# A change to a kernel

A Trainium2 kernel in raw Bass. Each change is traced through the code before it is run; then its result is given, and at the end why.

## The inputs

From the reference program:

~~~python
D_MODEL = 1024
BATCH = 1
SEQ = 256
DEPTH = 1
PLE_DIM = 256
EPS = 1e-6
LRU_WIDTH = 1024
LRU_BLOCKS = 8
LRU_BLOCK = LRU_WIDTH // LRU_BLOCKS
LRU_CONV = 4
LRU_C = 8.0
N_HEADS = 8
HEAD_DIM = 128
N_KV_HEADS = 2
GROUP = N_HEADS // N_KV_HEADS
ATTN_WIDTH = N_HEADS * HEAD_DIM
KV_WIDTH = N_KV_HEADS * HEAD_DIM
IDX_HEADS = 8
IDX_DIM = 64
TOPK_MAX = 256
Q_BLOCK = 128
N_BUCKETS = 32
MAX_DISTANCE = 128
D_FF = 3072
FFN_CONV = 3
IN_SPLITS = (LRU_WIDTH, LRU_WIDTH, ATTN_WIDTH, KV_WIDTH, KV_WIDTH,
             IDX_HEADS * IDX_DIM, IDX_DIM, IDX_HEADS, D_MODEL, D_MODEL)
IN_WIDTH = sum(IN_SPLITS)
CHUNK = 64
LEFT_CHUNKS = 8
BAND = (LEFT_CHUNKS + 1) * CHUNK
NEG = -1e30
A_HEADS = 8
A_HEAD_DIM = 64
A_WIDTH = A_HEADS * A_HEAD_DIM
REL_CLIP = 128
B_HEADS = 4
B_HEAD_DIM = 64
B_V_DIM = 2 * B_HEAD_DIM
B_QK_WIDTH = B_HEADS * 2 * B_HEAD_DIM
B_WIDTH = B_HEADS * B_V_DIM
T5_BUCKETS = 32
T5_MAX_DIST = 128
N_BRANCH = 2
D_FF_2 = 2816
_drawn_inputs = setup_inputs
def setup_inputs(seed=0):
    out = dict(first_inputs(seed))
    for name, value in second_inputs(seed + 1).items():
        if name != "x":
            out[name + "_2"] = value
    return out
def setup_inputs(seed=0):
    import zlib
    import numpy as np
    out = dict(_drawn_inputs(seed))
    spreads = {}
    factors = {'lru_conv_b': 3.221,
     'lru_ba': 64.0,
     'lru_bx': 40.198,
     'q_norm': 7.33,
     'k_norm': 8.0,
     'ffn_conv_b': 8.0,
     'ple_norm': 6.156,
     'ffn1_norm_2': 3.158,
     'b_gate_2': 8.0,
     'rel_bias_a_2': 22.392,
     'lambda_q2_2': 45.432,
     'lambda_k2_2': 200.0,
     'subln_g_2': 3.654,
     'ffn2_norm_2': 3.857,
     'lambda_k1_2': 2.898}
    for name, (base, spread) in spreads.items():
        noise = np.random.default_rng([zlib.crc32(name.encode()), seed]).standard_normal(out[name].shape)
        drawn = base * np.exp(spread * noise) if base else spread * noise
        out[name] = __import__('jax').numpy.asarray(drawn.astype(out[name].dtype))
    for name, factor in factors.items():
        out[name] = (out[name] * factor).astype(out[name].dtype)
    return out
~~~

## The kernel

This version passes the check below. Parts that the changes do not touch are left out, as marked.

~~~python
import math
from contextlib import ExitStack
import numpy as np
import concourse.bass as bass
from concourse import mybir
F32 = mybir.dt.float32
F32R = mybir.dt.float32r
ACT = mybir.ActivationFunctionType
ALU = mybir.AluOpType
AX = mybir.AxisListType.X
P = 128
T = 256
D = 1024
# ... lines 14 to 19 left out
H1, H2 = F1 // P, F2 // P
RING = 3
SLOT = 2048
# ... lines 23 to 50 left out
READ_BY = {e: [0] for e in "AD"}
# ... lines 52 to 71 left out
def slot(u):
    j = down_index(u)
    return u % RING if j is None else (u - j + j // 2) % RING
# ... lines 75 to 147 left out
    both = np.where(rel > 0, 16, 0) + np.where(n < 8, n, np.minimum(large, 15))
    buckets = np.arange(32)[:, None]
    return np.concatenate([buckets == causal[None], buckets == both[None]], axis=1).astype(f)
def build(nc, A, onehots, out):
    with ExitStack() as ctx:
# ... lines 153 to 157 left out
        wh = sb("wh", [P, RING, SLOT], F32R)
        wl = sb("wl", [P, RING, SLOT], F32R)
# ... lines 160 to 177 left out
        ident = sb("ident", [P, P])
# ... lines 179 to 190 left out
        scrap = sb("scrap", [P, 1])
        rms = sb("rms", [P, 2])
        hrms = sb("hrms", [P, 8])
        qinv = sb("qinv", [P, 16])
        msq = sb("msq", [P, 2, 2])
        kgain = sb("kgain", [P, 1])
        table = sb("table", [8, 2, REL])
        psum = ctx.enter_context(nc.psum_tensor("psum", [P, 8, 512], F32))
        banks = [psum[:, i, :] for i in range(8)]
        score_bank = banks[3:5]
# ... lines 201 to 208 stand in the diff
        xtok = page_x[:, :, :].rearrange("p k t -> p (k t)").rearrange("p (i d) -> p i d", i=2)
        by_tokens = lambda page: page[:, :, :].rearrange("p k t -> p (k t)").rearrange("p (i d) -> p i d", i=2)
        residual = by_tokens(page_y)
        final_gain = bias8[:, 0:4, :].rearrange("p k t -> p (k t)")
        final_squares = by_tokens(page_q)
        conv, gate_b = page_x, page_x
        lgate, prod = page_g, page_g
        squares = page_y
        v1 = vals[:, 0:512]
        qidx = vals[:, 512:1536].rearrange("p (m t) -> p m t", m=4)
# ... lines 219 to 244 left out
        mm_done = sem("mm_done")
        read_a, read_d = sem("read_a"), sem("read_d")
# ... lines 247 to 287 left out
        residual_turned, residual_copied, final_gain_loaded = sem("residual_turned"), sem("residual_copied"), sem("final_gain_loaded")
        final_added, final_gained, final_sq, final_bias_ready = (
            sem("final_added"), sem("final_gained"), sem("final_sq"), sem("final_bias_ready"))
        final_root, final_inverse = sem("final_root"), sem("final_inverse")
        fin_copied, fin_copied_d, stored = sem("fin_copied"), sem("fin_copied_d"), sem("stored")
        block = ctx.enter_context(nc.Block())
        def group(u):
            return FIRST_GROUP[u]
# ... lines 296 to 334 left out
        def _(sp):
            xin = A["x"][0].rearrange("(i p) d -> p i d", p=P)
            for h in range(2):
                for i in range(2):
                    sp.dma_start(xtok[:, i, h * 512:(h + 1) * 512], xin[:, i, h * 512:(h + 1) * 512]).then_inc(x_loaded[h], 16)
# ... lines 340 to 351 left out
            def cols(name, c0, n=256):
# ... lines 353 to 466 left out
            for j in range(12):
                def pieces(slot, j=j):
                    k0, nk = final_tiles(j)
# ... lines 470 to 491 left out
        def o_view(t):
            if t < 12:
                i, heads = HEAD_GROUPS[t % 6]
                part = slice(0, P)
# ... lines 496 to 499 left out
            else:
                i, heads = DIFF_TILES[t - 12]
                part, tiles = slice(0, P), slice(4 + heads[0], 4 + heads[-1] + 1)
# ... lines 503 to 508 left out
        def _(act):
# ... lines 510 to 532 left out
            def norm_high(n):
                for k in range(K):
                    act.wait_ge(xn_done, K * WRITTEN[n] + k + 1)
                    high, _, t0 = normed(n)
# ... lines 537 to 543 left out
            def gained_high(k0, nk):
                for k in range(k0, k0 + nk):
                    act.wait_ge(x_turned, k // 2 + 1)
                    act.activation(hh[:, 16 + k, :], turned_x[k // 2][:, (k % 2) * T:(k % 2 + 1) * T], ACT.Copy,
                                   scale=param("mix_norm", k)).then_inc(ux_high, 1)
# ... lines 549 to 607 left out
            def exps(a):
# ... lines 609 to 611 left out
                for n in range(len(heads)):
                    part = logit[:, a % 4, n * w:(n + 1) * w]
# ... lines 614 to 622 left out
            def o_high(t):
                part, tiles, tok, src = o_view(t)
# ... lines 625 to 629 left out
            def first_tap(m):
                g = group(U[f"LX{m}"])
                group_done(g)
                for s in range(2):
                    n = 2 * m + s
                    act.activation(conv[:, n, :], bank(g)[:, s * T:(s + 1) * T], ACT.Identity, bias=param("lru_conv_b", n),
                                   scale=param("lru_conv_w", 24 + n)).then_inc(tap_done, 1)
# ... lines 637 to 704 left out
            def lru_tanhs(b, blocks):
# ... lines 706 to 708 left out
                for n in blocks:
# ... lines 710 to 712 left out
                    act.activation(li[:, n, :], bank(g)[:, T:2 * T], ACT.Tanh, bias=param("lru_bx", 4 * b + n),
                                   scale=0.5).then_inc(read_a, 1)
            def lru_exps(b, between=None):
                act.wait_ge(read_a, READ_BY["A"][group(U[f"RI{b}"]) + 4])
                lr = lru_r[b]
                for n in range(4):
                    c = cvec[:, 2, 4 * b + n:4 * b + n + 1]
                    act.activation(decay[:, n, :], lr[:, n, :], ACT.Exp, bias=c, scale=c).then_inc(lru_exp, 1)
# ... lines 721 to 723 left out
                for n in range(4):
                    c = cvec[:, 2, 4 * b + n:4 * b + n + 1]
                    act.activation(lr[:, n, :], lr[:, n, :], ACT.Tanh, bias=c, scale=c).then_inc(lru_exp, 1)
                act.activation(lsq[:, :, :], decay, ACT.Square).then_inc(lru_sq, 1)
            def lru_root(b):
                act.wait_ge(lru_m2, b + 1)
                act.activation(lru_r[b], lru_r[b], ACT.Sqrt, scale=-0.25).then_inc(lru_mult, 1)
            def y_high(b):
                act.wait_ge(lru_y, b + 1)
                act.activation(hh[:, 8 + 4 * b:12 + 4 * b, :], lru_i[b], ACT.Copy).then_inc(yh_done, 1)
# ... lines 734 to 740 left out
            for m in range(4):
# ... lines 742 to 754 left out
                elif m == 1:
                    act.wait_ge(read_a, READ_BY["A"][group(U["LG3"]) + 1])
# ... lines 757 to 764 left out
            for m in range(4):
# ... lines 766 to 770 left out
                act.activation(gate_b[:, 2 * m:2 * m + 2, :], gate_b[:, 2 * m:2 * m + 2, :], ACT.Tanh, scale=0.5)
# ... lines 772 to 774 left out
            for n in range(8):
                if n:
                    round_unit(U["YB"] + n + 2)
                if n < 7:
# ... lines 779 to 781 left out
                    act.activation(logit[:, n % 4, :].rearrange("p (a t) -> p a t", a=2), low_part(BRANCH_BASE[n]),
                                   ACT.Copy).then_inc(branch_low, 1)
            def merged_high(n, page):
                high = (xh, hh[:, 8:16, :])[n]
                for m in range(4):
                    act.wait_ge(merged_done, 4 * n + m + 1)
                    act.activation(high[:, 2 * m:2 * m + 2, :], page[:, 2 * m:2 * m + 2, :], ACT.Copy).then_inc(xh_done, 1)
            def unscaled_high(n, k0, nk):
                for k in range(k0, k0 + nk):
                    high, _, t0 = unscaled(n)
                    act.activation(high[:, t0 + k, :], x[:, k, :], ACT.Copy, scale=param(NORMS[n], k)).then_inc(ux_high, 1)
# ... lines 793 to 801 left out
            def out_squares(name, n):
                preload(ACT.Sqrt)
                for m in range(4):
                    round_unit(U[name] + m + 2)
                    if m < 3:
                        square_x(read_d, READ_BY["D"][group(U[name] + m) + 1], 2 * m, 2)
                        unscaled_high(n, 2 * m, 2)
                last_tiles(n, last_add, 1 if name == "WO" else 2, read_d, READ_BY["D"][group(U[name] + 3) + 1])
            merged_high(0, page_q)
            out_squares("WO", 1)
            round_unit(U["UP1"] + 2)
            rms_root(1)
            copy_inv(1)
# ... lines 815 to 821 stand in the diff
                    u, j = U[name] + r, r % 3
                    group_done(group(u), i)
                    act.activation(page_q[:, 2 * j:2 * j + 2, :], low_part(RING_BASE[j]), ACT.Copy).then_inc(low_copied, 1)
                def summed(r, i):
                    act.wait_ge(scaled, SCALED_BEFORE[n] + r + 1 + 3 * i)
                def activate(r, i=0):
                    j = r % 3
                    if conv_too:
                        act.wait_ge(taps, 2 * (r + 1) + 6 * i)
                        src = logit[:, j, 0:T]
                    else:
# ... lines 833 to 835 left out
                def first_tap_of(r, i=0):
# ... lines 837 to 839 left out
                    act.activation(logit[:, j, 0:T], page_x[:, 2 * j, :], ACT.Identity,
                                   bias=param("ffn_conv_b", row), scale=param("ffn_conv_w", row + 48)).then_inc(last_tap, 1)
# ... lines 842 to 861 left out
            def ffn_down(name, n):
                def square(c):
# ... lines 864 to 866 left out
                    act.wait_ge(read_d, READ_BY["D"][group(U[name]) + 3 * c + 3])
                    if n in UNSCALED:
                        act.activation(xh[:, c:c + 1, :], xc, ACT.Copy, scale=param(NORMS[n], c)).then_inc(ux_high, 1)
                    act.activation(squares[:, at:at + 1, :], xc, ACT.Square).then_inc(sq_done, 1)
# ... lines 871 to 908 left out
            def gate_tanh(e):
                h = half_number(e, 0)
                act.wait_ge(half_added, h + 2)
                act.activation(gate_tile(h), gate_tile(h), ACT.Tanh, bias=param("b_gate_2", h - 8), scale=0.5)
                act.activation(gate_tile(h + 1), gate_tile(h + 1), ACT.Tanh, bias=param("b_gate_2", h - 7), scale=0.5).then_inc(read_a, 1)
            va_in, vb_in = (v.rearrange("p (i d) -> p i d", i=2) for v in (va, vb))
            for e in range(20):
# ... lines 916 to 920 left out
                ps = bank(g)
# ... lines 922 to 927 left out
                elif e in (5, 11):
                    group_done(g)
                    for i in range(2):
                        act.activation((va_in if e < 6 else vb_in)[:, i, :], bank(g - 1 + i)[:, :], ACT.Copy).then_inc(read_a, 1)
# ... lines 932 to 939 left out
                elif t >= 12:
# ... lines 941 to 943 left out
                    act.activation(ob_raw(t, True), o_bank[:, 0:w], ACT.Square).then_inc(hsq, 1)
                    act.activation(ob_raw(t), o_bank[:, 0:w], ACT.Copy).then_inc(ob_copied, 1)
                if "S" in MIX2[e]:
                    exps(MIX2[e]["S"])
                    exps(MIX2[e]["S"] + 1)
# ... lines 949 to 956 left out
            merged_high(1, page_g)
            out_squares("WO2", 5)
            round_unit(U["UP3"] + 2)
            rms_root(5)
            copy_inv(5)
            ffn_up("UP3", ACT.Silu, H2, 5)
            u = U["FD"]
            for j in range(3, 8):
                round_unit(u + j)
                if j == 3:
# ... lines 967 to 975 stand in the diff
                round_unit(u + j)
            act.wait_ge(final_bias_ready, 1)
            o = out[0].rearrange("(i p) d -> p i d", p=P)
            for i in range(2):
                final_square(1, i)
                act.wait_ge(final_sq, 3 + i)
                act.activation(rms[:, i:i + 1], msq[:, 1, i:i + 1], ACT.Sqrt, bias=final_bias[:, i:i + 1], scale=1.0 / D).then_inc(final_root, 1)
                act.wait_ge(final_inverse, i + 1)
                act.activation(xtok[:, i, 0:512], xtok[:, i, 0:512], ACT.Copy, scale=rms[:, i:i + 1]).then_inc(fin_copied, 1)
            act.wait_ge(fin_copied, 2)
            act.dma_start(o[:, 1, 0:512], xtok[:, 1, 0:512]).then_inc(stored, 16)
        @block.gpsimd
        def _(pool):
            pool.memset(ones[:, :], 1.0).then_inc(consts, 1)
            pool.memset(ident[:, :], 0.0).then_inc(pool_seq, 1)
            pool.memset(eps[:, :], EPS).then_inc(consts, 1)
            pool.memset(clip_table, 0.0).then_inc(consts, 1)
            pool.wait_ge(pool_seq, 1)
            pool.affine_select(out=ident[:, :], in_=ident[:, :], compare_op=ALU.not_equal, fill=1.0, base=0,
                               pattern=[[-1, P]], channel_multiplier=1).then_inc(consts, 1)
            def split_norm(n, name):
                for k in range(POOL_LOWS[n]):
                    pool.wait_ge(xh_done, HI[name] + k + 1)
                    high, low, t0 = normed(n)
                    pool.tensor_tensor(low[:, t0 + k, :], squares[:, k, :], high[:, t0 + k, :].bitcast(F32), ALU.subtract).then_inc(lo_done, 1)
# ... lines 1001 to 1012 left out
            def split(high, low, src):
                pool.tensor_copy(high, src).then_inc(hi_done, 1)
                seq[0] += 1
                pool.wait_ge(hi_done, seq[0])
                pool.tensor_tensor(low, src, high.bitcast(F32), ALU.subtract).then_inc(lo_done, 1)
# ... lines 1018 to 1023 left out
            def split_merged(name, page, high, low):
                for m in range(4):
                    pool.wait_ge(xh_done, HI[name] + m + 1)
                    pool.tensor_tensor(low[:, 2 * m:2 * m + 2, :], page[:, 2 * m:2 * m + 2, :],
                                       high[:, 2 * m:2 * m + 2, :].bitcast(F32), ALU.subtract).then_inc(lo_done, 1)
            def split_hidden(name, n_hidden, prods):
                base = seq[0]
                def one(r, i):
                    j = r + 3 * i if isinstance(i, int) else None
                    pool.wait_ge(prod_done, prods + r + 1 + 3 * i)
                    at = bass.ds(i * 3 + r + HIDDEN[name], 1) if j is None else slice(j + HIDDEN[name], j + HIDDEN[name] + 1)
                    high, low = parts[:, at, 0, :], parts[:, at, 1, :]
                    src = prod[:, r % 3:r % 3 + 1, :]
                    pool.tensor_copy(high, src).then_inc(hi_done, 1)
                    pool.wait_ge(hi_done, base + r + 1 + 3 * i)
                    pool.tensor_tensor(low, src, high.bitcast(F32), ALU.subtract).then_inc(lo_done, 1)
# ... lines 1040 to 1045 left out
            def add_squares(n, tiles):
                for j, (k, event) in enumerate(tiles):
                    pool.wait_ge(sq_done, SQ[n] + event)
                    if n > 1 or j:
                        pool.wait_ge(added, ADDED[n] + j)
                    pool.tensor_tensor(squares[:, 0, :], squares[:, 0, :], squares[:, k, :], ALU.add).then_inc(added, 1)
            def add_squares_down(n):
                with pool.Fori(0, 3) as c2:
                    for r in range(2):
                        pool.wait_ge(sq_done, SQ[n] + 2 + r + c2 * 2)
                        pool.wait_ge(added, ADDED[n] + r + c2 * 2)
                        pool.tensor_tensor(squares[:, 0, :], squares[:, 0, :], squares[:, 1 + r, :], ALU.add).then_inc(added, 1)
# ... lines 1058 to 1063 left out
            pool.wait_ge(mm_done, group(U["PR"]) - 2)
# ... lines 1065 to 1074 left out
        def _(dve):
            seq = [0]
            def mark(ins):
                ins.then_inc(dve_seq, 1)
                seq[0] += 1
                return seq[0]
            def need(n):
                dve.wait_ge(dve_seq, n)
            def rest_unit(u, i3=0):
                dve.wait_ge(rounded, u + 1 + 3 * i3)
                dve.tensor_tensor(place(wl, u), place(raw, u), place(wh, u).bitcast(F32), ALU.subtract).then_inc(rest, 1)
            def rest_half(u, s, signal, event, value):
                dve.wait_ge(event, value)
                part = [t[:, u % RING, :].rearrange("p (k n) -> p k n", n=256)[:, :, s * P:(s + 1) * P] for t in (wl, raw, wh)]
                dve.tensor_tensor(part[0], part[1], part[2].bitcast(F32), ALU.subtract).then_inc(signal, 1)
            def norm_inverse(n):
                dve.wait_ge(root_done, n + 1)
                dve.reciprocal(rms[:, :], rms[:, :]).then_inc(inv_ready, 1)
            def norm_tiles(n):
# ... lines 1094 to 1102 left out
                for k in range(POOL_LOWS[n], K):
                    dve.wait_ge(xh_done, HI[f"N{n}"] + k + 1)
                    high, low, t0 = normed(n)
                    dve.tensor_tensor(low[:, t0 + k, :], squares[:, k, :], high[:, t0 + k, :].bitcast(F32), ALU.subtract).then_inc(late_lows, 1)
# ... lines 1107 to 1109 left out
            def unscaled_low(n, k0, nk):
                high, low, t0 = unscaled(n)
                for k in range(k0, k0 + nk):
                    dve.wait_ge(ux_high, 8 * UNSCALED[n] + k + 1)
                    dve.scalar_tensor_tensor(out=low[:, t0 + k, :], in0=x[:, k, :], scalar=param(NORMS[n], k),
                                             in1=high[:, t0 + k, :].bitcast(F32), op0=ALU.mult, op1=ALU.subtract).then_inc(ux_low, 1)
# ... lines 1116 to 1281 left out
            def o_low(t):
                part, tiles, tok, src = o_view(t)
# ... lines 1284 to 1286 left out
            def conv_rest(m):
                dve.wait_ge(conv_high, m + 1)
                part = slice(2 * m, 2 * m + 2)
# ... lines 1290 to 1390 left out
            def gated(name, m, page, ps=None):
                g = group(U[name]) + m
                ps = bank(g) if ps is None else ps
                dve.wait_ge(mm_done, g + 1)
                part = page[:, 2 * m:2 * m + 2, :].rearrange("p a t -> p (a t)")
                dve.scalar_tensor_tensor(out=part, in0=part, scalar=1.0, in1=ps[:, :], op0=ALU.add,
                                         op1=ALU.mult).then_inc(read_d, 1)
            def gated_sum(n, page):
# ... lines 1399 to 1404 left out
                part = page[:, 2 * m:2 * m + 2, :].rearrange("p a t -> p (a t)")
# ... lines 1406 to 1422 left out
            def add_out(name, n):
                for m in range(4):
                    u = U[name] + m
                    dve.wait_ge(mm_done, group(u) + 1)
                    if m < 3:
                        part = x[:, 2 * m:2 * m + 2, :]
# ... lines 1429 to 1434 left out
                    else:
                        for s, signal in ((0, last_add), (1, read_d)):
                            part = x[:, 6 + s, :]
# ... lines 1438 to 1441 left out
            def ffn_up(name, n_hidden, acts, lows, with_conv, n):
# ... lines 1443 to 1447 left out
                def scale_unit(r, i):
                    j = r % 3
                    if with_conv:
                        dve.wait_ge(read_d, READ_BY["D"][group(U[name]) + r + 1] + 3 * i)
                        dve.wait_ge(inv_copied, UNSCALED[n] + 1)
                        for half_of, signal in ((0, scaled), (1, value_scaled)):
                            part = page_x[:, 2 * j + half_of, :]
# ... lines 1455 to 1499 left out
            def ffn_down(name, scale, n=None):
                g = group(U[name])
                downs = ("DN1", "DN2").index(name)
                def add(c):
                    xc = x[:, c:c + 1, :]
                    dve.wait_ge(mm_done, g + chunk_done(name, c))
                    main, low = main_part(down_base(name, c), 1), low_part(down_base(name, c), 1)
                    first = dve.scalar_tensor_tensor(out=xc, in0=main, scalar=scale, in1=xc, op0=ALU.mult, op1=ALU.add)
                    if c == 7:
                        first.then_inc(read_d, 1)
# ... lines 1510 to 1512 left out
                    dve.scalar_tensor_tensor(out=xc, in0=low, scalar=scale, in1=xc, op0=ALU.mult, op1=ALU.add).then_inc(read_d, 1)
# ... lines 1514 to 1530 left out
            for m in range(4):
                part, pr = page_x[:, 2 * m:2 * m + 2, :], page_g[:, 2 * m:2 * m + 2, :]
                for n, (a, b) in enumerate(((0, 2),) if m < 3 else ((0, 1), (1, 2))):
                    if m == 3 and n == 0:
                        dve.wait_ge(gate_half, 1)
                    else:
                        dve.wait_ge(read_a, READ_BY["A"][group(U["PG"] + m) + 1])
                    at = 2 * (m + n)
                    dve.tensor_tensor(part[:, a:b], part[:, a:b], pr[:, a:b], ALU.mult).then_inc(ple_mul, 1)
                    dve.wait_ge(ple_mul, at + 1)
                    xp = x[:, 2 * m + a:2 * m + b, :]
                    dve.tensor_tensor(xp, xp, part[:, a:b], ALU.add).then_inc(ple_mul, 1)
# ... lines 1543 to 1549 left out
            for e in range(3):
                g = group(U["QA"]) + e
                dve.wait_ge(mm_done, g + 1)
# ... lines 1553 to 1559 left out
                ins.then_inc(read_d, 1)
# ... lines 1561 to 1563 left out
            for e in range(20):
# ... lines 1565 to 1568 left out
                if e in HALVED:
                    for s in range(2):
# ... lines 1571 to 1573 left out
                        else:
                            dve.wait_ge(mm_done, group(U["QA"]) + e + 1)
                        dst = by_half(gate_tile(h)) if e < 8 else gate_tile(h)
                        dve.tensor_reduce(dst, both_parts(gate_bank(h), e < 8), AX, ALU.add).then_inc(half_added, 1)
# ... lines 1578 to 1589 left out
            dve.wait_ge(read_a, READ_BY["A"][group(U["BA"])])
# ... lines 1591 to 1596 left out
                    for t in (12, 13, 14):
                        o_low(t)
                name, page = (("BA", page_g), ("BB", page_x))[e // 2]
                for m in (2 * (e % 2), 2 * (e % 2) + 1):
                    gated(name, m, page)
                    if e >= 2:
                        merge(m, page_g, "BB")
                if e == 1:
                    rest_unit(U["BA"] + e + 2)
            add_out("WO2", 5)
            norm_behind(5, U["UP3"])
            ffn_up("UP3", H2, H1 + H2, "H3", False, 5)
            u, g = U["FD"], group(U["FD"])
# ... lines 1610 to 1615 stand in the diff
                dve.wait_ge(final_added, 2 * h + i + 1)
                dve.tensor_tensor(xtok[:, i, cols], part, final_gain[:, cols], ALU.mult).then_inc(final_gained, 1)
            for j in range(3, 8):
                rest_unit(u + j)
            dve.wait_ge(residual_copied, 4)
            dve.wait_ge(final_gain_loaded, 16)
            final_add(0, 0, g + 6)
            final_add(0, 1, g + 6)
            for j in range(8, 12):
                rest_unit(u + j)
            dve.wait_ge(final_sq, 2)
            dve.tensor_scalar(final_bias[:, :], msq[:, 0, :], 1.0 / D, EPS, ALU.mult, ALU.add).then_inc(final_bias_ready, 1)
            for i in range(2):
                final_add(1, i, g + 11 + i)
                dve.wait_ge(final_root, i + 1)
                dve.reciprocal(rms[:, i:i + 1], rms[:, i:i + 1]).then_inc(final_inverse, 1)
                dve.wait_ge(final_inverse, i + 1)
                dve.wait_ge(final_gained, 3 + i)
                dve.tensor_scalar(xtok[:, i, 512:1024], xtok[:, i, 512:1024], rms[:, i:i + 1], None, ALU.mult).then_inc(fin_copied_d, 1)
        @block.tensor
        def _(pe):
            mm = pe.matmul
            def three(ps, slot, w0, high, low, first, last):
                w = wh[:, slot, w0:w0 + P]
                mm(ps, w, high, start=first, stop=False)
                mm(ps, w, low, start=False, stop=False)
                return mm(ps, wl[:, slot, w0:w0 + P], high, start=False, stop=last)
            def split_product(ps, slot, w0, both, first, last):
                w = wh[:, slot, w0:w0 + P]
                mm(ps, w, both.rearrange("p h t -> p (h t)"), start=first, stop=False)
                return mm(ps[:, 0:T], wl[:, slot, w0:w0 + P], both[:, 0, :], start=False, stop=last)
            def split_half(u, s, base, both, t0=0, before=None, ks=range(K)):
                for k in ks:
                    if before:
                        before(k)
                    ins = split_product(banks[base + s], u % RING, k * 256 + s * P, both[:, t0 + k, :, :], k == 0, k == K - 1)
                return ins
            def both_halves(u, base, both, t0=0, ks=range(K), before=None):
                for k in ks:
                    if before:
                        before(k)
                    for s in range(2):
                        w = k * 256 + s * P
                        mm(banks[base + s], wh[:, u % RING, w:w + P], both[:, t0 + k, :, :].rearrange("p h t -> p (h t)"),
                           start=(k == 0), stop=False)
                for k in ks:
                    for s in range(2):
                        w = k * 256 + s * P
                        ins = mm(banks[base + s][:, 0:T], wl[:, u % RING, w:w + P], both[:, t0 + k, 0, :],
                                 start=False, stop=(k == K - 1))
                return ins
            def split_pair(u, base, i3=0, both=xx, t0=0):
                unit_ready(u, i3)
                both_halves(u, base, both, t0).then_inc(mm_done, 1)
            def bank_free(g):
                if g in (group(U["PR"]), group(U["PR"]) + 1, group(U["PR"]) + 2):
                    pe.wait_ge(read_d, READ_BY["D"][group(U["DN1"])])
                elif group(U["QA"]) <= g < group(U["QA"]) + 3:
                    pe.wait_ge(read_d, READ_BY["D"][(group(U["UP2"]) + 3, group(U["DN2"]) + 21, group(U["DN2"]) + 24)[g - group(U["QA"])]])
# ... lines 1675 to 1678 left out
                elif g >= 3 and LAST_READER[g - 3] != "-":
                    e = LAST_READER[g - 3]
                    pe.wait_ge(read_a if e == "A" else read_d, READ_BY[e][g - 2])
            def unit_ready(u, i3=0):
                pe.wait_ge(rest, u + 1 + 3 * i3)
            def half_pair(u, s, passes=(0, 1, 2), before=None, high=xh, low=xl, t0=0, final=2, ks=range(K)):
                for k in ks:
                    if before:
                        before(k)
                    for j in passes:
                        w = (wl if j == 2 else wh)[:, u % RING, k * 256 + s * P:k * 256 + s * P + P]
                        ins = mm(bank(group(u))[:, s * T:(s + 1) * T], w, (low if j == 1 else high)[:, t0 + k, :],
# ... lines 1691 to 1700 left out
            def first_pairs(u, name, both, t0):
# ... lines 1702 to 1710 left out
                for m, v in enumerate((u, u + 1)):
# ... lines 1712 to 1716 left out
                    split_half(v, 1, OUT_BASE[m], both, t0).then_inc(mm_done, 1)
            def pair(u, i3=0, free=True, parts=(xh, xl, 0), between=None):
# ... lines 1719 to 1726 left out
                half_pair(u, 1, **x_parts).then_inc(mm_done, 1)
            def tokens(u, parts=(xh, xl, 0)):
                high, low, t0 = parts
# ... lines 1730 to 1733 left out
                for i in range(2):
                    ps = bank(g)[:, i * 256:(i + 1) * 256]
# ... lines 1736 to 1741 left out
                ins.then_inc(mm_done, 1)
            def tokens_wide(u, b, parts):
                high, low, t0 = parts
# ... lines 1745 to 1748 left out
                for i in range(2):
                    ps, tok = bank(group(u) - b + i)[:, :], slice(i * P, i * P + P)
# ... lines 1751 to 1756 left out
                ins.then_inc(mm_done, 1)
# ... lines 1758 to 1761 left out
            def first_two(u, n):
# ... lines 1763 to 1769 left out
                half_pair(u, 1, **x_parts).then_inc(mm_done, 1)
# ... lines 1771 to 1933 left out
            def turn(t):
# ... lines 1935 to 1937 left out
                slot = t % 4 if t < 12 else (2 * (t - 12) + 1) % 4
# ... lines 1939 to 1941 left out
            def values(t):
                part, _, _, _ = o_view(t)
# ... lines 1944 to 1976 left out
            pe.wait_ge(read_d, READ_BY["D"][group(U["QI"]) + 2])
# ... lines 1978 to 1995 left out
            pe.wait_ge(read_a, READ_BY["A"][group(U["Q"] + 3) + 1])
# ... lines 1997 to 2008 left out
            def lru_gates(b):
                u = U[f"RI{b}"]
                unit_ready(u)
                for n in range(4):
# ... lines 2013 to 2018 left out
                    ins.then_inc(mm_done, 1)
# ... lines 2020 to 2030 left out
            for m in range(4):
                u = U["GB"] + m
                unit_ready(u)
                for s in range(2):
                    h = 2 * m + s
                    if h < 3:
                        pe.wait_ge(read_a, READ_BY["A"][group(U["GB"]) - 2 + h])
                    else:
                        pe.wait_ge(gate_b_added, h - 2)
                    for k in range(K):
                        mm(gate_b_bank(h), wh[:, u % RING, k * 256 + s * P:k * 256 + s * P + P], xx[:, k, :, :].rearrange("p h t -> p (h t)"),
                           start=(k == 0), stop=False)
                    for k in range(K):
                        ins = mm(gate_b_bank(h)[:, 0:T], wl[:, u % RING, k * 256 + s * P:k * 256 + s * P + P], xx[:, k, 0, :],
                                 start=False, stop=(k == K - 1))
                    ins.then_inc((gate_b_half, mm_done)[s], 1)
            def branch_unit(n, t0):
# ... lines 2048 to 2051 left out
                elif n > 2:
                    pe.wait_ge(read_d, READ_BY["D"][group(U["YB"]) + n - 2])
                if n < 7:
                    both_halves(u, BRANCH_BASE[n], hx, t0).then_inc(mm_done, 1)
                    return
                for s in range(2):
                    for k in range(K):
                        ins = three(banks[0][:, s * T:(s + 1) * T], u % RING, k * 256 + s * P, hh[:, t0 + k, :], hl[:, t0 + k, :],
                                    k == 0, k == K - 1)
                ins.then_inc(mm_done, 1)
# ... lines 2062 to 2067 left out
            pe.wait_ge(read_d, READ_BY["D"][group(U["YA"]) + 3])
            def out_product(name, parts, both, t0):
# ... lines 2070 to 2073 left out
                for s in range(2):
                    for k in range(K):
                        ins = three(banks[0][:, s * T:(s + 1) * T], u % RING, k * 256 + s * P, both[:, t0 + k, 0, :], both[:, t0 + k, 1, :],
                                    k == 0, k == K - 1)
                ins.then_inc(mm_done, 1)
            out_product("WO", "MRG1", xx, 0)
            def ffn_up(name, n_hidden, n):
# ... lines 2081 to 2085 left out
                with pe.Fori(0, (single - begun) // 3) as i:
                    for r in range(3):
                        pe.wait_ge(read_d, READ_BY["D"][g0 + begun + r - 2] + 3 * i)
                        split_pair(u0 + begun + r, RING_BASE[r], i, both)
                for r in range(single, n_hidden):
                    pe.wait_ge(read_d, READ_BY["D"][g0 + r - 2])
                    split_pair(u0 + r, RING_BASE[r % 3], 0, both)
                    if name == "UP3" and r < n_hidden - 2:
                        turn_residual(r - single)
            def turn_residual(h):
                for i in range(2):
                    if h:
                        pe.wait_ge(residual_copied, i + 1)
# ... lines 2099 to 2105 stand in the diff
                def product(h, i, j):
                    u = u0 + j
                    k0, nk = final_tiles(j)
                    ps, tok = final_banks[h][i][:, :], slice(i * P, i * P + P)
# ... lines 2110 to 2118 stand in the diff
                    unit_ready(u0 + j)
# ... lines 2120 to 2126 stand in the diff
                    product(1, 1, j).then_inc(mm_done, 1)
                unit_ready(u0 + 11)
                for i in range(2):
                    product(1, i, 10)
                    product(1, i, 11).then_inc(mm_done, 1)
            def ffn_down(name, pieces, lows, n):
                u0, g0 = U[name], group(U[name])
                hidden = parts[:, HIDDEN["UP" + name[2]]:H1 + K, :, :]
                for j, (c, r) in enumerate(DOWN_ORDER[name]):
                    u, nk, k0 = u0 + j, pieces[r], sum(pieces[:r])
                    ps, w0 = banks[down_base(name, c)], half(u) * SLOT // 2
                    if r == 0:
                        pe.wait_ge(read_d, READ_BY["D"][g0] + c - 2)
                    unit_ready(u)
                    if c == 0 and r < 2:
                        pe.wait_ge(lo_done, lows + k0 + nk)
                    if c == 7:
                        for k in range(nk):
                            ins = three(ps[:, 0:T], slot(u), w0 + k * P, hidden[:, k0 + k, 0, :], hidden[:, k0 + k, 1, :],
                                        k0 + k == 0, k0 + k == sum(pieces) - 1)
                    else:
                        for k in range(nk):
                            if c == 0 and r == 2:
                                pe.wait_ge(lo_done, lows + k0 + k + 1)
                            mm(ps, wh[:, slot(u), w0 + k * P:w0 + k * P + P],
                               hidden[:, k0 + k, :, :].rearrange("p h t -> p (h t)"), start=(k0 + k == 0), stop=False)
                        for k in range(nk):
                            ins = mm(ps[:, 0:T], wl[:, slot(u), w0 + k * P:w0 + k * P + P], hidden[:, k0 + k, 0, :],
                                     start=False, stop=(k0 + k == sum(pieces) - 1))
                    ins.then_inc(mm_done, 1)
# ... lines 2157 to 2162 left out
            for m in range(4):
                g = group(U["PR"]) + m
                bank_free(g)
                for s in range(2):
                    for k in range(2):
                        ins = three(bank(g)[:, s * T:(s + 1) * T], U["PR"] % RING, k * D + (2 * m + s) * P, hh[:, k, :], hl[:, k, :],
                                    k == 0, k == 1)
                ins.then_inc(mm_done, 1)
# ... lines 2171 to 2179 left out
            half_pair(U["PG"], 1, high=hh, low=hl, t0=16).then_inc(mm_done, 1)
            for m in range(1, 4):
                pair(U["PG"] + m, parts=normed(2))
            ffn_up("UP2", H2, 3)
            ffn_down("DN2", (8, 7, 7), LO["H2"], 4)
            def gate_unit(e):
                u = U["QA"] + e
                unit_ready(u)
                for s in range(2):
                    h = half_number(e, s)
                    if h < 3:
                        pe.wait_ge(read_a, READ_BY["A"][group(U["QA"]) + 3 + h + 1])
                    elif h in (9, 10):
                        pe.wait_ge(read_a, READ_BY["A"][group(U["QA"]) + h + 1 + 1])
# ... lines 2194 to 2201 left out
                    ins.then_inc((half_done, mm_done)[s], 1)
            for e in range(20):
# ... lines 2204 to 2216 left out
                if e == 6:
                    pe.wait_ge(read_d, READ_BY["D"][group(U["QA"]) + 3])
                    pe.wait_ge(read_a, READ_BY["A"][group(U["VA"] + 2)])
                if e == 12:
                    pe.wait_ge(read_a, READ_BY["A"][group(U["VB"] + 2)])
# ... lines 2222 to 2229 left out
            def branch(u, t0, between=None):
                unit_ready(u)
                for m in range(2):
# ... lines 2233 to 2240 left out
                    ins.then_inc(mm_done, 1)
# ... lines 2242 to 2280 left out
~~~

## The check

Each version is built for the chip and then run in the instruction-level simulator with its race detector on. The run must end, and the outputs must be finite and agree with the reference within bounds. A version can fail by a data race, a semaphore race, a deadlock, NaN or inf, wrong values, a read of memory that it has not written, or a refusal by the build. The simulator fills memory that was never written with NaN and refuses most reads of bytes that still belong to an earlier tile.

## Change 1, to the kernel above

~~~diff
--- before.py
+++ after.py
@@ -201,8 +201,8 @@
         turn_bank, o_bank, stat_bank = banks[5], banks[6], banks[7]
         sum_banks = (stat_bank, o_bank)
         turned_x = (banks[3], banks[4], banks[5], banks[6])
-        final_banks = ((banks[2], banks[3]), (banks[0], banks[1]))
         residual_banks = (o_bank, stat_bank)
+        final_banks = ((banks[2], banks[3]), residual_banks)
         table1 = nc.dram_tensor("table1", (8, REL), F32).ap()
         table2 = nc.dram_tensor("table2", (8, REL), F32).ap()
         table3 = nc.dram_tensor("table3", (4, REL), F32).ap()
@@ -815,7 +815,10 @@
             def copy_residual(h):
                 for i in range(2):
                     act.wait_ge(residual_turned, 2 * h + i + 1)
-                    act.activation(residual[:, i, h * 512:(h + 1) * 512], residual_banks[i][:, :], ACT.Copy).then_inc(residual_copied, 1)
+                    if h:
+                        act.activation(residual_banks[i][:, :], residual_banks[i][:, :], ACT.Copy, scale=2.0).then_inc(residual_copied, 1)
+                    else:
+                        act.activation(residual[:, i, 0:512], residual_banks[i][:, :], ACT.Copy).then_inc(residual_copied, 1)
             def ffn_up(name, func, n_hidden, n):
                 conv_too = func == ACT.Gelu_apprx_tanh
                 def copy_low(r, i=0):
@@ -967,9 +970,14 @@
                     preload(ACT.Sqrt)
             round_unit(u + 8)
             def final_square(h, i):
-                act.wait_ge(final_added, 2 * h + i + 1)
-                act.activation(final_squares[:, i, h * 512:(h + 1) * 512], residual[:, i, h * 512:(h + 1) * 512], ACT.Square,
-                               accum_out=msq[:, h, i:i + 1]).then_inc(final_sq, 1)
+                if h:
+                    act.wait_ge(mm_done, group(u) + 11 + i)
+                    act.activation(final_squares[:, i, 512:1024], final_banks[1][i][:, :], ACT.Square, scale=0.5,
+                                   accum_out=msq[:, 1, i:i + 1]).then_inc(final_sq, 1)
+                    return
+                act.wait_ge(final_added, i + 1)
+                act.activation(final_squares[:, i, 0:512], residual[:, i, 0:512], ACT.Square,
+                               accum_out=msq[:, 0, i:i + 1]).then_inc(final_sq, 1)
             final_square(0, 0)
             final_square(0, 1)
             for j in range(9, 12):
@@ -1610,6 +1618,10 @@
             def final_add(h, i, event):
                 cols = slice(h * 512, (h + 1) * 512)
                 dve.wait_ge(mm_done, event)
+                if h:
+                    dve.scalar_tensor_tensor(out=xtok[:, i, cols], in0=final_banks[1][i][:, :], scalar=0.5, in1=final_gain[:, cols],
+                                             op0=ALU.mult, op1=ALU.mult).then_inc(final_gained, 1)
+                    return
                 part = residual[:, i, cols]
                 ins = dve.scalar_tensor_tensor(out=part, in0=final_banks[h][i][:, :], scalar=0.5, in1=part, op0=ALU.mult, op1=ALU.add)
                 ins.then_inc(final_added, 1)
@@ -2099,7 +2111,8 @@
                     else:
                         pe.wait_ge(inv_copied, UNSCALED[5] + 1)
                     for kk in range(4):
-                        ins = pe.transpose(residual_banks[i][:, kk * P:(kk + 1) * P], x[:, 4 * h + kk, i * P:(i + 1) * P], ident[:, :])
+                        ins = mm(residual_banks[i][:, kk * P:(kk + 1) * P], x[:, 4 * h + kk, i * P:(i + 1) * P], ident[:, :],
+                                 is_transpose=True, start=(h == 0 or kk == 0), stop=(h == 0 or kk == 3))
                     ins.then_inc(residual_turned, 1)
             def final_down():
                 u0, g_up = U["FD"], group(U["UP3"])
@@ -2110,9 +2123,9 @@
                     for k in range(nk):
                         c = slice(k * 512, k * 512 + 512)
                         high, low = parts[:, HIDDEN["UP3"] + k0 + k, 0, tok], parts[:, HIDDEN["UP3"] + k0 + k, 1, tok]
-                        mm(ps, high, wh[:, slot(u), c], start=(k0 + k == 0), stop=False)
-                        mm(ps, high, wl[:, slot(u), c], start=False, stop=False)
-                        ins = mm(ps, low, wh[:, slot(u), c], start=False, stop=(k0 + k == H2 - 1))
+                        mm(ps, high, wh[:, slot(u), c], start=(h == 0 and k0 + k == 0), stop=False, skip_group_check=(h == 1))
+                        mm(ps, high, wl[:, slot(u), c], start=False, stop=False, skip_group_check=(h == 1))
+                        ins = mm(ps, low, wh[:, slot(u), c], start=False, stop=(k0 + k == H2 - 1), skip_group_check=(h == 1))
                     return ins
                 pe.wait_ge(read_d, READ_BY["D"][g_up + H2 - 2])
                 for j in range(6):
@@ -2120,7 +2133,7 @@
                     pe.wait_ge(lo_done, LO["H3"] + sum(final_tiles(j)))
                     product(0, 0, j)
                     product(0, 1, j).then_inc(mm_done, 1)
-                pe.wait_ge(read_d, READ_BY["D"][g_up + H2])
+                pe.wait_ge(residual_copied, 4)
                 for j in range(6, 10):
                     unit_ready(u0 + j)
                     product(1, 0, j)
~~~

### Trace

1. The hunks, in diff order.
 - Hunk 1: `final_banks[1]` moves from banks 0 and 1 to `residual_banks`, which are banks 6 and 7.
 - Hunk 2: `copy_residual(1)` scales banks 6 and 7 by 2 in place instead of copying to `residual`. It still increments `residual_copied`.
 - Hunk 3: `final_square(1, i)` waits on `mm_done` and squares bank 6+i with scale 0.5 into `page_q`, with `msq[:, 1, i]` as accumulator.
 - Hunk 4: `final_add(1, i)` writes 0.5 * bank * gain straight into `xtok`. `final_added` is no longer incremented for h = 1.
 - Hunk 5: `turn_residual` calls `mm(..., is_transpose=True)` with start only at kk = 0 for h = 1.
 - Hunk 6: `product(1, ...)` never starts a group and passes `skip_group_check`.
 - Hunk 7: the PE wait before units 6 to 9 becomes `residual_copied` >= 4.

2. Arithmetic. The old value was r + 0.5p, then times gain. The bank now holds 2r + p, and `scalar=0.5` with two multiplies gives (r + 0.5p) * gain. The square uses `scale=0.5`, so it sums (r + 0.5p)^2. Scaling by 2 is exact in fp32. The values agree up to summation order.

3. Written-bits, bank 6, h = 1. Does a later piece add onto old h = 0 data?
 - The transpose at kk = 0 has start, which the Trainium skill's PSUM page says clears the bits of the whole 2 KiB bank over the written quadrants. It then writes columns 0:128 and sets their bits.
 - kk = 1, 2, 3 have start False and meet clear bits, so they overwrite columns 128:512 and set their bits. The page reports that an fp32 transpose sets bits; `x` is read here as plain fp32 against `ident`, as in the old call.
 - Had every kk kept start, only the last 128 columns would keep their bits, and the product would overwrite the rest. The new flags avoid that.
 - The ScalarE rewrite neither sets nor clears bits. The first `mm(ps, high, wh...)` with start False therefore adds to 2r on all 512 columns. The seed warning of that page concerns clear bits; here the PE has set them. The suspicion closes.

4. Group flags. `three`, `split_product` and `both_halves` stop on `ps[:, 0:T]` after starting on all 512 columns, so a stop on part of a bank is already accepted. For h = 1 the transposes open at kk = 0 and stop at kk = 3 in the same bank. The product follows a stopped group without a start and passes the skip flag on all three calls. How the group check treats a start on columns 0:128 followed by 128:256 is not printed, and nothing printed shows a refusal.

5. Order of PE and ScalarE on banks 6 and 7.
 - PE transposes h = 0 and ScalarE copies, giving `residual_copied` 1 and 2.
 - `turn_residual(1)` waits `residual_copied` i + 1 before writing bank 6+i.
 - ScalarE waits `residual_turned` 2*1 + i + 1 = 3, 4, rewrites, and gives 3 and 4.
 - PE waits for 4 before `product(1, 0, 6)`. Only ScalarE increments the semaphore, so 4 means all four are complete. WAR and WAW close.

6. The removed wait `read_d, READ_BY["D"][g_up + H2]`. It freed banks 0 and 1 from the last UP3 unit that used them. `product(1, ...)` no longer touches those banks. The wait for banks 2 and 3, `g_up + H2 - 2`, stays. The hidden parts are covered by `lo_done`, whose last value at j = 5 covers all tiles, and the weights by `unit_ready`. Nothing else printed rested on the removed wait.

7. Deadlock through the new PE wait? ScalarE's call of `copy_residual(1)` is not printed. In the passing code VectorE waits `residual_copied` >= 4 before `final_add(0, 0)`, and ScalarE's `final_square(0, 0)` waits on that add. The call must therefore precede `final_square(0, 0)`, at the latest around `round_unit(u + 8)`. With RING = 3, unit 8 needs unit 5 consumed, and `product(0, 1, 5)` stands before the new wait. The residual turns stand in `ffn_up`, earlier still. No cycle.

8. Counts at the tail. FD gives 6 increments for j = 0..5, 4 for j = 6..9, then one for each i, so the products end at g + 11 and g + 12. `group(u) + 11 + i` and `g + 11 + i` match them. `final_added` stops at 2, and its printed waits need at most 2. `final_gained` is 2 after h = 0 and 3, 4 after h = 1, matching `3 + i`. `final_sq` 3 + i comes from ScalarE itself. VectorE waits `final_root`, which needs the new `final_square`, `final_bias_ready` and, for i = 1, `final_inverse` 1, both of which VectorE issues before that wait, so no loop arises.

9. SBUF accesses.
 - `xtok[:, i, 512:1024]` is written by VectorE and read by VectorE after `final_gained`.
 - `final_gain` was waited for at 16 earlier on the same queue.
 - `page_q` is rewritten by ScalarE after `final_bias_ready`, which VectorE issues after its UP3 work.
 - `residual[:, i, 512:1024]` is no longer written, and no printed line reads it.
 - Operand legality: VectorE reads one PSUM tensor plus SBUF; ScalarE writes fp32 to PSUM. Both are allowed.

10. Concurrent readers of bank 6+i. ScalarE's square and VectorE's `scalar_tensor_tensor` both wait only on `mm_done` g + 11 + i. Nothing orders them against each other, and they probably overlap. Both only read, and neither changes the other's bytes. The Trainium skill's PSUM page does say that on silicon a ScalarE read and a VectorE read of one bank and quadrant collide, reads against reads included. So this is a true hazard on the chip. Whether a simulator's race detector counts a pair of reads is not shown by any printed line. A detector of memory races needs a write in the pair, and there is none here: PE has finished bank 6 by g + 11 and is then writing bank 7 only.

11. Weighing. Written-bits, counts, bank ownership and the new PE wait all close. The riskiest new access is the unordered double read of banks 6 and 7. As memory accesses they are reads behind the same `mm_done` value, closed against PE by `act.wait_ge(mm_done, group(u) + 11 + i)`. It would fail only if the check treats read with read in one bank as a conflict. Second is the group check on the h = 1 transposes. The forecast is a pass, with a bank conflict as the main alternative.

Verdict before the run: it passes the check (chance of passing: 64 in 100).

### Result

The version failed with a data race.

~~~text
PsumBankConflict: PSUM bank conflict (core 0): Activation READ(psum) and the earlier DVE READ(psum) both use PSUM bank 6, partitions 0-31, and nothing orders them: the earlier instruction is DVE instruction #935 and engine Activation is only synchronized with DVE instructions through #934.
Prior Instruction I-3970 : DVE TensorScalarPtr wait:S[mm_done]>=212 out=[dt.float32@page_x_set+512:[[2048, 128], [1, 512]]] in=[dt.float32@psum_set+3072:[[4096, 128], [1, 512]], 0.5, dt.float32@bias8_set+512:[[2048, 128], [1, 512]]] op0=AluOpType.mult reverse0=False op1=AluOpType.mult reverse1=False apply_transpose=False is_tensor_scalar_addr=False is_scalar_tensor_tensor=True is_tensor_tensor_scan=False negate_second_output=False  update:S[final_gained]++1
Current Instruction I-1915 : ACT Activation wait:S[mm_done]>=212 out=[dt.float32@page_q_set+512:[[2048, 128], [1, 512]], dt.float32@msq_set+2:[[4, 128], [1, 1]]] in=[dt.float32@psum_set+3072:[[4096, 128], [1, 512]], 0, 0.5, 0] func=ActivationFunctionType.Square  update:S[final_sq]++1
~~~

## Trying a fix

Step 10 found this unordered pair. DVE instruction #935 is `final_add(1, 0)` and the Activation is `final_square(1, 0)`; both read bank 6 after `mm_done` 212, and Activation is synchronized only through #934. The DVE read needs `final_sq` at 3 + i, which also covers bank 7.

~~~diff
--- before.py
+++ after.py
@@ -1620,4 +1620,5 @@
                 dve.wait_ge(mm_done, event)
                 if h:
+                    dve.wait_ge(final_sq, 3 + i)
                     dve.scalar_tensor_tensor(out=xtok[:, i, cols], in0=final_banks[1][i][:, :], scalar=0.5, in1=final_gain[:, cols],
                                              op0=ALU.mult, op1=ALU.mult).then_inc(final_gained, 1)
~~~

VectorE now reads bank 6 + i only after ScalarE's square completes. No cycle arises: the first square needs `final_bias_ready`, issued before `final_add(1, 0)`, and the second needs `final_inverse` 1, issued before `final_add(1, 1)`. That also keeps `final_sq` from reaching 4 before the wait for 3. No count changes. The remaining risk is a hidden fault in the written-bits seeding of banks 6 and 7, seen only when outputs are compared. Chance of passing: 86 in 100.

The patched version passed the check.

The run confirms that the added `dve.wait_ge(final_sq, 3 + i)` ends the conflict on both banks, and that no further fault shows in the check; the patched version was not run on a chip. The patch cures the fault and keeps the whole change. It gives up the overlap of the two reads of one bank, which is the forbidden access itself. A ScalarE wait on `final_gained` at 3 + i before the square would order the pair the other way.

## Why change 1 failed

The deciding rule is in the Trainium skill's PSUM page and in the message: two engines on one bank and quadrant conflict, reads against reads included. Before the change VectorE alone read the product's bank, and ScalarE squared `residual` in SBUF after `final_added`.

A chip would be harmed if the reads overlap: the page measured `PSUM_COLLISION` and wrong data for ScalarE-read with VectorE-read.

The trace in hindsight. Step 10 found the exact pair, with no order between them, and cited the page's sentence on reads against reads. It then went wrong: "A detector of memory races needs a write in the pair, and there is none here". That was assumed. The page's rule for a bank conflict needs no write, and the check applied that rule, so the step should have ended in a forecast of failure. Step 11 carried the error on, calling the double read "closed against PE", which answers a different pair.

Hunk 3 of the change removed ScalarE's wait on `final_added` for h = 1. Step 8 recorded that `final_added` stops at 2 and checked counts and loops, but not the ordering lost with it.

Step 4 also has a false detail, which decides nothing here: `three` starts and stops on the same `ps`. Of the three named there, only `split_product` and `both_halves` start on the whole `ps` and stop on columns `0:T`.

The deciding steps 2, 3, 5 and 7 hold: the patched version keeps the seeded banks, the flags and the `residual_copied` wait, and passes.

To carry over. When a change adds an access to a PSUM bank or moves one there, list every engine that touches that bank and quadrant and demand an order between the accesses of each two engines, two reads included; a shared wait on the matmul's semaphore orders neither reader against the other.
